# A change to a kernel

A Trainium2 kernel in raw Bass. Each change is traced through the code before it is run; then its result is given, and at the end why.

## The inputs

From the reference program:

~~~python
D_MODEL = 1024
BATCH = 1
SEQ = 256
DEPTH = 1
GRID_W = 64
CTX_LEN = 256
D_MIX = D_MODEL
CONV_CH = D_MIX // 2
CONV_WIDTH = 31
N_HEADS = 8
HEAD_DIM = (D_MIX - CONV_CH) // N_HEADS
ATTN_W = N_HEADS * HEAD_DIM
NA_ROWS = 8
NA_COLS = 16
QB_W = 16
KB_W = 32
N_EXPERTS = 16
D_EXPERT = 2048
EC_FACTOR = 2
N_MOD = 6
EPS = 1e-6
NEG_INF = -1e30
W_IN_COLS = 2 * CONV_CH + 3 * ATTN_W
DEPTH_2 = 2
CHUNK = 64
Q_BLOCK = 128
N_A_LAYERS = DEPTH_2 // 2
N_B_LAYERS = DEPTH_2 - N_A_LAYERS
NEG = -1e30
A_HEADS = 16
A_HEAD_DIM = D_MODEL // A_HEADS
IDX_HEADS = 8
IDX_DIM = 64
TOPK_MAX = 256
A_IN_COLS = A_HEADS * A_HEAD_DIM + 2 * A_HEAD_DIM + IDX_HEADS * IDX_DIM + IDX_DIM + IDX_HEADS
N_BUCKETS = 32
MAX_DISTANCE = 128
B_HEADS = 16
QK_NOPE = 64
QK_ROPE = 32
QK_DIM = QK_NOPE + QK_ROPE
V_DIM = 64
KV_LORA = 256
Q_LORA = 384
ROPE_THETA = 10000.0
D_FF = 4 * D_MODEL
_drawn_inputs = setup_inputs
def setup_inputs(seed=0):
    out = dict(first_inputs(seed))
    for name, value in second_inputs(seed + 1).items():
        if name != "x":
            out[name + "_2"] = value
    return out
def setup_inputs(seed=0):
    import zlib
    import numpy as np
    out = dict(_drawn_inputs(seed))
    spreads = {}
    factors = {'norm_mix_g': 3.491,
     'conv_b': 2.843,
     'conv_ln_g': 3.9,
     'conv_ln_b': 3.824,
     'rpb': 5.154,
     'norm_ffn_g': 2.805,
     'a_q_norm_2': 8.0,
     'a_k_norm_2': 8.0,
     'kv_norm_2': 8.0,
     'kv_lora_norm_2': 8.0,
     'k_norm_2': 8.0,
     'b_attn_norm_2': 8.0,
     'b_q_lora_norm_2': 8.0,
     'b_q_norm_2': 8.0}
    for name, (base, spread) in spreads.items():
        noise = np.random.default_rng([zlib.crc32(name.encode()), seed]).standard_normal(out[name].shape)
        drawn = base * np.exp(spread * noise) if base else spread * noise
        out[name] = jnp.asarray(drawn.astype(out[name].dtype))
    for name, factor in factors.items():
        out[name] = (out[name] * factor).astype(out[name].dtype)
    return out
~~~

## The kernel

This version passes the check below. Parts that the changes do not touch are left out, as marked.

~~~python
from contextlib import ExitStack
import numpy as np
import concourse.bass as bass
from concourse import mybir
F32 = mybir.dt.float32
F32R = mybir.dt.float32r
ALU = mybir.AluOpType
ACT = mybir.ActivationFunctionType
AX = mybir.AxisListType.X
P = 128
T = 256
NT = T // P
D = 1024
KD = D // P
# ... lines 15 to 17 left out
GRID_W = 64
CONV_CH = 512
TAPS = 31
PAD = TAPS // 2
NA_HEADS = 8
NA_ROWS, NA_COLS = 8, 16
HD = 64
RPB_R, RPB_C = 2 * NA_ROWS - 1, 2 * NA_COLS - 1
# ... lines 26 to 28 left out
CAP = 2 * T // N_EXP
# ... lines 30 to 37 left out
QK_NOPE, QK_ROPE, QK_DIM = 64, 32, 96
# ... lines 39 to 46 left out
C_ID, C_TRI, C_ONE, C_IOTA, C_COL, C_COS, C_SIN, C_REV, C_CHR, C_END = (
# ... lines 48 to 50 left out
V_CB, V_LG, V_LB, V_KVL, V_QL, V_AQ, V_AK, V_KN, V_QN, V_END = 72, 76, 80, 84, 86, 89, 90, 91, 92, 93
# ... lines 52 to 83 left out
class Banks:
    def __init__(self, full, free, chunk_used):
        self.full, self.free, self.chunk_used = full, free, chunk_used
        self.fills, self.signals, self.at, self.last, self.marks = [0] * 8, [0] * 8, {}, 7, {}
    def add(self, name, chunk=None, among=range(8)):
# ... lines 89 to 91 left out
        self.last = b
# ... lines 93 to 99 left out
    def filled(self, name):
        b, _, n, chunk = self.at[name]
        return (self.full[b], n) if chunk is None else (self.chunk_used, chunk + 1)
    def fill_sem(self, name):
        return self.full[self.at[name][0]]
    def drain_sem(self, name):
        return self.free[self.at[name][0]]
    def wait_free(self, eng, name):
        b, n, _, _ = self.at[name]
        if n:
            eng.wait_ge(self.free[b], n)
    def wait_all_free(self, eng, mark, among=range(8)):
# ... lines 112 to 116 left out
        self.eng, self.sem, self.n, self.turn = eng, sem, 0, 0
# ... lines 118 to 125 left out
def two_blocks(nc, I, out, rel_scratch):
    ctx = ExitStack()
    with ctx:
        def sb(name, shape, dtype=F32, scope=ctx):
            return scope.enter_context(nc.sbuf_tensor(name, shape, dtype))
        sems = {}
        def sem(name):
            if name not in sems:
                sems[name] = ctx.enter_context(nc.semaphore(name))
            return sems[name]
        REGIONS = {"ring": [SLOTS, SLOT], "xn": [NT, D], "feat": [4096], "big": [6144], "mid": [4096], "low": [4096],
                   "prob": [2048]}
        with ExitStack() as overlay:
            ring, xn, feat, big, mid, low, prob = (sb(n, [P] + w, scope=overlay) for n, w in REGIONS.items())
# ... lines 140 to 168 left out
        ident, tri, ones, reverse, chkmask_r = (con[:, c:c + P] for c in (C_ID, C_TRI, C_ONE, C_REV, C_CHR))
        iota, colmask = con[:, C_IOTA:C_IOTA + CAP], con[:, C_COL:C_COL + GRID_W]
        eps, warm = stat(1), stat(1)
        ctxt = cut(low, 0, NT, D)
        sg = cut(low, 2048, 4, T)
        acc = cut(low, 3072, 4, T)
        ytm = cut(low, 2048, NT, CONV_CH)
        g1bc, g2y = cut(low, 0, D), low[:, 1024:1536]
        mixT = cut(feat, 0, KD, T)
        bias = cut(big, 0, NT, NA_HEADS, T)
# ... lines 179 to 181 left out
        modrow = [prob[:, 0:512], big[:, 4608:5120], big[:, 4096:4608]]
        brow2 = big[:, 5632:6144]
        bias_row = [brow[:, 0, :], brow[:, 1, :], brow2]
        xnf = xn[:, :, :].rearrange("p t d -> p (t d)")
        qT1 = cut(xnf, 0, 4, T)
# ... lines 187 to 193 stand in the diff
        sgx, xsT, hid, hidT = low[:, 1536:2048], cut(low, 2048, KD, CAP), low[:, 2304:2816], cut(low, 2816, 4, P)
        S4, gst, ysb = low[:, 3328:3584], cut(low, 3584, NT, 4, CAP), prob[:, 1024:1536]
        affT, work16 = low[0:N_EXP, 3840:4096], prob[0:N_EXP, 1536:1792]
        hA = cut(prob, 0, KD, T)
# ... lines 198 to 228 left out
        def chunk(src):
# ... lines 230 to 234 left out
        proj = {}
# ... lines 236 to 306 left out
        chunk_used = sem("chunk_used")
        banks = Banks([sem(f"bank_full{b}") for b in range(8)], [sem(f"bank_free{b}") for b in range(8)], chunk_used)
        def group(*names, chunk=None, among=range(8)):
            for i, name in enumerate(names):
                banks.add(name, chunk if i == len(names) - 1 else None, among)
# ... lines 312 to 315 left out
        lower = range(4)
        group("a0", "a1", chunk=proj["a"], among=lower)
        group(*(f"cT{i}" for i in range(4)), among=range(4, 8))
        group("g0", among=lower)
        group("g1", chunk=proj["g"], among=lower)
        group("mod1", among=[6], chunk=mods[1, 3])
# ... lines 322 to 346 stand in the diff
                group(f"{name}0{n}")
            for n in range(2):
                group(f"{name}1{n}", chunk=cs[n])
        out_groups("wo", wo1)
        banks.mark("sums")
        group(*(f"x2T{i}" for i in range(4)), "lg", "ab2", "affT", "mkT", "pos", among=range(4))
        banks.mark("experts")
        group(*(f"hT{i}" for i in range(4)), among=range(6))
# ... lines 355 to 361 left out
        group("qiT0", "qiT1", "wi", "kiT", "kT", "ix0", "ix1", "ix2", "ix3", "ix4", "ix5",
              among=[b for b in unscored if b != held_back])
# ... lines 364 to 366 left out
        def pair_groups(pre, beside={}):
# ... lines 368 to 408 left out
        in_parts += ["ckvT", "dqT0", "dqT1"] + [f"m1T{i}" for i in range(4)]
        pool_split = [pa_c[3]] + wo2 + [first_mlp[0]] + wo3 + [first_mlp[1]]
        def high_no(n):
# ... lines 412 to 425 stand in the diff
        def bk(name):
            return bank[banks.bank(name)]
        GATE, UP, MISC, TURN = bank[0], bank[1], bank[2], bank[3]
# ... lines 429 to 432 left out
        norms = {n: tuple(stat(NT) for _ in range(3)) for n in ("rx", "rc", "r2", "rf", "ra", "rm0", "rb", "rm1", "rkv", "rq", "rkr")}
        half_ss = stat(NT * 2).rearrange("p (t d) -> p t d", t=NT)
        ra_eps = stat(NT)
        ln_st, ln_mv, ln_sd, ln_r = stat(2 * 6), stat(2 * 2), stat(2), stat(2)
# ... lines 437 to 441 left out
        at_m, at_s, at_r = (stat(8).rearrange("p (b h) -> p b h", b=4) for _ in range(3))
# ... lines 443 to 445 left out
        def _(sp):
            def stream(n, src, reuse=0, turn=0):
                if last_user(n, slot(n)):
                    sp.wait_ge(chunk_used, last_user(n, slot(n)) + turn)
                sp.dma_start(held_as(n, src), src).then_inc(slot_full[slot(n)], 16)
            sp.dma_start(ident, I["constants"][:, C_ID:C_ID + P]).then_inc(sem("ld_ident"), 16)
            sp.dma_start(x[:, :, :], I["x"][0].rearrange("(t p) d -> p t d", p=P)).then_inc(sem("ld_x"), 16)
# ... lines 453 to 456 left out
            sp.wait_ge(chunk_used, last_user(n, slot(n)))
            sp.dma_start(a_rows[0], chunks[n][:, 0:4, :]).then_inc(sem("a_first"), 16)
            stream(mods[0, 3], chunks[mods[0, 3]])
            sp.dma_start(a_rows[1], chunks[n][:, 4:8, :]).then_inc(slot_full[slot(n)], 16)
            sp.dma_start(ctxt, I["ctx"][0].rearrange("(t p) d -> p t d", p=P)).then_inc(sem("ld_ctx"), 16)
            sp.dma_start(con[:, C_TRI:C_END], I["constants"][:, C_TRI:C_END]).then_inc(sem("ld_con"), 16)
            for n in range(proj["a"] + 1, FIRST_EXP):
                stream(n, chunks[n])
            def expert_src(e, i):
                if i < 8:
                    w = I["w_gate" if i < 4 else "w_up"][0, e, 2 * P * (i % 4):2 * P * (i % 4 + 1), :]
                else:
                    w = I["w_down"][0, e, 4 * P * (i - 8):4 * P * (i - 7), :]
# ... lines 470 to 476 stand in the diff
            for i in range(PER_EXP):
                stream(FIRST_EXP + PER_EXP + i, expert_src(1, i))
            with sp.Fori(2, N_EXP) as e:
# ... lines 480 to 495 left out
            for t in range(NT):
                sp.wait_ge(sem("x_out"), t + 1)
                sp.dma_start(out[0, t * P:(t + 1) * P, :], x[:, t, :]).then_inc(sem("st_out"), 16)
            sp.wait_ge(sem("st_out"), 16 * NT)
        @block.gpsimd
        def _(pool):
# ... lines 502 to 506 left out
            def weights_low(n):
                width = width_of(n)
                pool.wait_ge(sem("w_high"), split_no(n) + 1)
# ... lines 510 to 522 stand in the diff
            low_a, raw_a, high_a = a_parts(1)
# ... lines 524 to 535 stand in the diff
            pool.wait_ge(sem("xf"), 2 * NT)
            pool.wait_ge(sem("rel_saved"), 16)
            pool.dma_start(strips, bass.AP(rel_scratch.tensor, 0, [[1, P], [REL, HEADS], [1, 384]]))\
                .then_inc(sem("ld_strips"), 16)
            pool.memset(low[:, 3072:3840], 0.0).then_inc(sem("pad_cleared"), 1)
# ... lines 541 to 564 left out
            def split_both(n):
# ... lines 566 to 568 left out
                pool.wait_ge(chunk_used, last_user(n, high_slot(n)))
                for part in range(8):
                    cs = slice(width * part, width * (part + 1))
                    pool.tensor_copy(high(n, 8 * width)[:, cs], loaded(n, 8 * width)[:, cs]).then_inc(sem("w_high_pool"), 1)
                    pool.wait_ge(sem("w_high_pool"), 8 * wo3.index(n) + part + 1)
# ... lines 574 to 576 left out
            for rows, at, after in ((kT3, C_MK, dq_c), (qT3, C_MQ, uq_c[1])):
                pool.wait_ge(chunk_used, after + 1)
# ... lines 579 to 584 left out
        def _(act):
# ... lines 586 to 614 left out
            def rms(name, src, junk, width, ready=None, tiles=range(NT)):
                ss, rs, _ = norms[name]
# ... lines 617 to 628 left out
            act.wait_ge(sem("eps"), 1)
# ... lines 630 to 650 left out
            def inputs_high(who, name):
                for i in range(4):
# ... lines 653 to 655 left out
                    for k in (2 * i, 2 * i + 1):
                        last = act.activation(hx[who][0][:, k, :], bk(f"{name}{i}")[:, (k % 2) * T:(k % 2 + 1) * T], ACT.Identity,
                                              bias=mvec(0, who, k), scale=A1[:, who, k:k + 1])
# ... lines 659 to 663 left out
            for half in range(2):
                act.wait_ge(*(loads(proj["a"]) if half else (sem("a_first"), 16)))
# ... lines 666 to 674 left out
            for dst, src in ((kn_bc, I["k_norm_2"].rearrange("(a d) -> a d", a=1)), (qn_bc, I["b_q_norm_2"])):
                act.dma_start(dst[:, :], src[:, QK_NOPE:].to_broadcast([P, QK_ROPE])).then_inc(sem("ld_kn"), 16)
# ... lines 677 to 682 left out
            weights_high(proj["k"])
            for i in range(2):
                act.wait_ge(*banks.filled(f"q{i}"))
                act.activation(qT1[:, 2 * i:2 * i + 2, :].rearrange("p a (t b) -> p (a t) b", t=NT)[:, :, ::-1],
                               bk(f"q{i}")[:, :].rearrange("p (a b) -> p a b", a=4), ACT.Copy, scale=HD ** -0.5).then_inc(banks.drain_sem(f"q{i}"), 1)
# ... lines 688 to 725 stand in the diff
                    act.wait_ge(sem(pre + "_max"), i + 1)
                    for h in range(heads):
                        last = act.activation(pexp[i % 3][:, h * n:(h + 1) * n], bk(f"{pre}S{i}")[:, h * n:(h + 1) * n],
                                              ACT.Exp, bias=at_m[:, i % 4, h:h + 1], scale=scale(i, h) if scale else 1.0,
                                              accum_out=at_s[:, i % 4, h:h + 1])
                    last.then_inc(banks.drain_sem(f"{pre}S{i}"), 1)
                def high_out(j):
                    rows, tokens = pair_rows(j)
                    act.wait_ge(*banks.filled(f"{pre}X{j}"))
                    act.activation(parts_out[0][:, rows, tokens],
                                   bk(f"{pre}X{j}")[:, 0:T].rearrange("p (a b) -> p a b", a=2), ACT.Copy).then_inc(sem(pre + "_hi"), 1)
                exp(0)
                for i in range(N_AT):
                    if i + 1 < N_AT:
                        exp(i + 1)
                    n = tile_step(i)[1] * 2 // P
                    act.wait_ge(*banks.filled(f"{pre}T{i}"))
                    act.activation(pT[i % 4][:, 0:n, :], bk(f"{pre}T{i}")[:, 0:n * P].rearrange("p (a b) -> p a b", a=n),
                                   ACT.Copy).then_inc(banks.drain_sem(f"{pre}T{i}"), 1)
                    if i >= 3 and i % 2:
                        high_out((i - 3) // 2)
# ... lines 747 to 757 stand in the diff
                    last = act.activation(mixT[:, m, :], bk(f"yT{i}")[:, (m % 2) * T:(m % 2 + 1) * T], ACT.Silu,
                                          bias=vT[:, V_LB + m:V_LB + m + 1], scale=vT[:, V_LG + m:V_LG + m + 1])
                last.then_inc(banks.drain_sem(f"yT{i}"), 1)
            def parts_high(name, dst, n=4, v=None):
                for i in range(n):
                    act.wait_ge(*banks.filled(f"{name}{i}"))
                    if v is None:
                        last = act.activation(dst[0][:, 2 * i:2 * i + 2, :],
# ... lines 766 to 771 left out
            def mlp_units(layer):
                n0 = 2 * N_FC * layer
                def units(c, turn=0):
                    for half in range(2):
                        if half == 0:
                            act.wait_ge(sem("ml_up"), turn + (N_FC * layer + c + 1))
                        else:
                            act.wait_ge(chunk_used, 2 * turn + (mlp_chunk(layer, c, False) + 1))
# ... lines 780 to 795 left out
            for i in (1, 3):
                act.wait_ge(*banks.filled(f"x2T{i}"))
                for k in (2 * i, 2 * i + 1):
                    last = act.activation(hA[:, k, :], bk(f"x2T{i}")[:, (k % 2) * T:(k % 2 + 1) * T], ACT.Identity,
                                          bias=B2[:, k:k + 1], scale=A2[:, k:k + 1])
                last.then_inc(banks.drain_sem(f"x2T{i}"), 1)
            act.wait_ge(sem("lg_max"), 1)
            for t in range(NT):
                last = act.activation(aff[:, t, :], bk("lg")[:, t * N_EXP:(t + 1) * N_EXP], ACT.Exp, bias=lg_m[:, t:t + 1],
                                      accum_out=lg_s[:, t:t + 1])
# ... lines 806 to 810 left out
            ss, rs, _ = norms["rf"]
            for t in range(NT):
                act.wait_ge(sem("ex_sum"), NT * (N_EXP - 1) + t + 1)
                for d in range(2):
                    act.activation(xn[:, t, 512 * d:512 * d + 512], SUM[2 * t + d][:, :], ACT.Square,
                                   accum_out=half_ss[:, t, d:d + 1]).then_inc(sem("rf_halves"), 1)
            for t in range(NT):
                act.wait_ge(sem("xf"), 2 * t + 2)
                z_ss, z_root, _ = norms["ra"]
# ... lines 820 to 905 left out
            for t in range(NT):
                last = act.activation(cut(prob, 1300, NT, QK_ROPE)[:, t, :], ckr[:, t, KV_LORA:], ACT.Square,
                                      accum_out=ss_kr[:, t:t + 1])
# ... lines 909 to 927 left out
            def query_latents(half, tiles):
                for t in tiles:
                    for m in range(2):
                        g, h = f"uq{t}{2 * half + m}", 8 * half + 4 * m
                        src = bk(g)[:, 0:4 * QK_DIM].rearrange("p (a b) -> p a b", a=4)
# ... lines 933 to 964 left out
        def _(pe):
# ... lines 966 to 970 left out
            def end(ins, name):
                ins.then_inc(chunk_used if banks.at[name][3] is not None else banks.fill_sem(name), 1)
# ... lines 973 to 1017 left out
            def mod_products(r, kp):
                n = mods[r, kp]
                need(n)
                if kp == 0:
                    banks.wait_free(pe, f"mod{r}")
                for kk in range(2):
                    k = 2 * kp + kk
                    for j in range(4):
                        last = pe.matmul(bk(f"mod{r}")[32 * j:32 * j + 32, :], sc[:, k, :],
                                         held(n, 2)[:, kk, 512 * j:512 * j + 512], start=(k == 0), stop=(k == KD - 1))
                used(last)
# ... lines 1029 to 1052 left out
            def feature_major(name, n, inputs):
# ... lines 1054 to 1056 left out
                for i, (m, h) in enumerate(tiles):
# ... lines 1058 to 1060 left out
                    for k in range(KD):
# ... lines 1062 to 1066 left out
                            if k % 2 == 0:
                                pe.wait_ge(*drained(f"xT{k // 2}"))
                        last = split_product(bk(g)[:, (i % 2) * T:(i % 2 + 1) * T],
                                             [w[:, k, m * P:(m + 1) * P] for w in split_as(n, KD, 512)],
# ... lines 1071 to 1076 stand in the diff
                if name != "v":
                    feature_major(name, proj[name], hx if name == "k" else hx[0:1])
# ... lines 1079 to 1084 stand in the diff
                elif name != "v":
                    mod_products(1, "gqkv".index(name))
            def mod_broadcast(i):
                n = (4, 5, 10, 11)[i]
                j = n % 4
# ... lines 1090 to 1129 stand in the diff
                    scores(i)
                def turn_out(j):
                    rows, tokens = pair_rows(j)
                    t = j // 4
                    pe.wait_ge(*drained(f"{pre}O{8 * t + rows.stop - 1}"))
# ... lines 1135 to 1141 left out
                for i in range(N_AT + 2):
                    if i + 2 < N_AT:
                        score_group(i + 2)
                    if i < N_AT:
                        n = tile_step(i)[1]
                        pe.wait_ge(*drained(f"{pre}S{i}"))
# ... lines 1148 to 1151 left out
                    if 0 < i <= N_AT:
                        pe.wait_ge(*drained(f"{pre}T{i - 1}"))
                        banks.wait_free(pe, f"{pre}O{i - 1}")
                        nb = tile_step(i - 1)[0] + 1
                        for h in range(2):
                            for b in range(nb):
                                last = pe.matmul(bk(f"{pre}O{i - 1}")[:, HD * h:HD * (h + 1)], pT[(i - 1) % 4][:, h * nb + b, :],
                                                 outputs(i - 1, h, b), start=(b == 0), stop=(b == nb - 1))
                        end(last, f"{pre}O{i - 1}")
                    if i >= 3 and i % 2:
                        turn_out((i - 3) // 2)
# ... lines 1163 to 1200 stand in the diff
                if ks[0] == 0:
                    pe.wait_ge(*drained("yT1"))
                for t in range(NT):
# ... lines 1204 to 1341 left out
            for g in range(6):
                t, n, heads = index_group(g)
# ... lines 1344 to 1348 left out
            def sa_scores(i):
                t, n, _ = tile_step(i)
# ... lines 1351 to 1483 left out
            def la_scores(i):
                t, n, _ = tile_step(i)
# ... lines 1486 to 1500 left out
        def _(dve):
            link = Link(dve, sem("dve_order"))
            def split(ap, a):
                return ap.rearrange("p (a b) -> p a b", a=a)
            def normed(name, dst, src, width, t):
                _, rs, rr = norms[name]
# ... lines 1507 to 1536 left out
            dve.memset(eps, EPS).then_inc(sem("eps"), 1)
# ... lines 1538 to 1550 left out
            def mod_row(r):
                dve.wait_ge(*banks.filled(f"mod{r}"))
                dve.wait_ge(sem("ld_brow"), 64)
                dve.tensor_tensor(modrow[r], bk(f"mod{r}")[:, :], bias_row[r], ALU.add)\
                    .then_inc(banks.drain_sem(f"mod{r}"), 1)
            def mod_columns(r):
                dve.wait_ge(*banks.filled(f"modT{r}"))
                src = bk(f"modT{r}")[:, :].rearrange("p (c j g) -> p c j g", c=4, j=4)[:, :, :, 0:2]
                dve.tensor_copy(modT[:, r, :, :, :], src).then_inc(banks.drain_sem(f"modT{r}"), 1)
# ... lines 1560 to 1608 left out
            def conv(i):
# ... lines 1610 to 1612 left out
                def tap(b, j, out):
                    m = 2 * i + b
                    dve.wait_ge(sem("conv_tap"), n0 + 2 * j + (b - 1))
                    dve.scalar_tensor_tensor(out=out, in0=vpad[:, m, bass.ds(j, T)], scalar=cw[:, m, bass.ds(j, 1)],
                                             in1=run[b], op0=ALU.mult, op1=ALU.add).then_inc(sem("conv_tap"), 1)
                for b in range(2):
                    m = 2 * i + b
                    dve.tensor_scalar(run[b], vpad[:, m, 0:T], cw[:, m, 0:1], vT[:, V_CB + m:V_CB + m + 1],
                                      ALU.mult, ALU.add).then_inc(sem("conv_tap"), 1)
# ... lines 1622 to 1630 left out
            dve.wait_ge(sem("conv_tap"), 4 * TAPS)
            def broadcast_row(i):
                dve.wait_ge(*banks.filled(f"bc{i}"))
                rows = slice(0, P) if i < 2 else slice(64 * (i - 2), 64 * (i - 1))
                dst = g1bc[:, 512 * i:512 * (i + 1)] if i < 2 else g2y[rows, :]
                dve.tensor_copy(dst, bk(f"bc{i}")[rows, :]).then_inc(banks.drain_sem(f"bc{i}"), 1)
            def conv_moments():
                for t in range(NT):
                    dve.wait_ge(*banks.filled(f"yc{t}"))
                    last = dve.bn_stats(ln_st[:, 6 * t:6 * t + 6], bk(f"yc{t}")[:, :])
                link(last)
                for t in range(NT):
                    last = dve.bn_aggr(ln_mv[:, 2 * t:2 * t + 2], ln_st[:, 6 * t:6 * t + 6])
                last.then_inc(sem("ln_var"), 1)
            def conv_normed():
                dve.wait_ge(sem("ln_sd"), 1)
                link(dve.reciprocal(ln_r, ln_sd))
                for t in range(NT):
                    dve.tensor_scalar(ytm[:, t, :], bk(f"yc{t}")[:, :], ln_mv[:, 2 * t:2 * t + 1], ln_r[:, t:t + 1],
# ... lines 1650 to 1691 stand in the diff
                    s = split(bk(f"{pre}S{i}")[:, 0:2 * n], 2)
                    dve.wait_ge(*banks.filled(f"{pre}S{i}"))
                    if add_biases:
                        add_biases(i, s)
                    last = dve.tensor_reduce(at_m[:, i % 4, :], s, AX, ALU.max, negate=True)
                    if scales:
                        link(last)
                        last = dve.tensor_tensor(at_m[:, i % 4, :], at_m[:, i % 4, :], scales(i), ALU.mult)
                    last.then_inc(sem(pre + "_max"), 1)
                def output(i):
                    dve.wait_ge(*drained(f"{pre}S{i}"))
                    link(dve.reciprocal(at_r[:, i % 4, :], at_s[:, i % 4, :]))
                    dve.wait_ge(*banks.filled(f"{pre}O{i}"))
                    first = HD * head_at(i, 0)
                    dve.tensor_tensor(split(token_out[:, i // 8, first:first + 2 * HD], 2), split(bk(f"{pre}O{i}")[:, 0:2 * HD], 2),
                                      at_r[:, i % 4, :].unsqueeze(2).to_broadcast([P, 2, HD]), ALU.mult)                        .then_inc(banks.drain_sem(f"{pre}O{i}"), 1)
                def low_out(j):
                    rows, tokens = pair_rows(j)
                    dve.wait_ge(sem(pre + "_hi"), j + 1)
# ... lines 1711 to 1714 left out
                for i in range(N_AT):
                    if i + 1 < N_AT:
                        maxima(i + 1)
                    if i:
                        output(i - 1)
                    if i >= 4 and i % 2 == 0:
                        low_out((i - 4) // 2)
                    if between:
                        between(i)
# ... lines 1724 to 1749 stand in the diff
                dve.wait_ge(*drained(name))
            scale_vector(A2[:, :], 4, 0, V_FFN)
            for j in range(2):
# ... lines 1753 to 1776 left out
            dve.tensor_reduce(lg_m, split(bk("lg")[:, 0:NT * N_EXP], NT), AX, ALU.max, negate=True).then_inc(sem("lg_max"), 1)
            dve.wait_ge(*drained("lg"))
            link(dve.reciprocal(lg_r, lg_s))
            dve.tensor_tensor(aff, aff, lg_r.unsqueeze(2).to_broadcast([P, NT, N_EXP]), ALU.mult).then_inc(sem("aff"), 1)
# ... lines 1781 to 1787 left out
            def take_largest(values, rest, m8, rounds):
                for r in rounds:
                    src = rest if r else values
# ... lines 1791 to 1905 left out
            def index_sum(g):
                t, n, heads = index_group(g)
# ... lines 1908 to 1949 left out
            def sa_bias(i, s):
                t, n, _ = tile_step(i)
# ... lines 1952 to 1964 left out
            def gained_low(n, gain, ks):
                if ks[0] == 0:
                    dve.wait_ge(sem("w_high"), high_no(n) + 1)
                w, hi, lo = held_as(n, chunks[n]), *split_as(n, KD, width_of(n) // KD)
# ... lines 1969 to 1973 left out
            def mlp(layer, done, norm=None):
                parts_low(f"m{layer}T", hA2, v=V_MLP + KD * layer)
                def units(c, blocks=0):
                    for half in range(2):
                        dve.wait_ge(sem("ml_relu"), 2 * blocks + (2 * N_FC * layer + 2 * c + half + 1))
                        r = relu_sb[half]
                        hi, lo = (u[:, 2 * half:2 * half + 2, :].rearrange("p a b -> p (a b)") for u in uT[c % 3])
# ... lines 1981 to 2090 left out
            def query_turn(part):
                if part:
                    dve.wait_ge(sem("q3"), 1)
                qr = Q3[:, :, hn * part:hn * part + hn, QK_NOPE:]
# ... lines 2095 to 2148 left out
~~~

## The check

Each version is built for the chip and then run in the instruction-level simulator with its race detector on. The run must end, and the outputs must be finite and agree with the reference within bounds. A version can fail by a data race, a semaphore race, a deadlock, NaN or inf, wrong values, a read of memory that it has not written, or a refusal by the build. The simulator fills memory that was never written with NaN and refuses most reads of bytes that still belong to an earlier tile.

## Change 1, to the kernel above

~~~diff
--- before.py
+++ after.py
@@ -187,7 +187,11 @@
         kT1 = cut(mid, 0, 4, 512)
         v1 = cut(mid, 2048, 4, 512)
         browf = brow[:, :, :].rearrange("p a b -> p (a b)")
-        pexp = [browf[:, 512 * i:512 * i + 512] for i in (0, 2, 1)]
+        pexp = [browf[:, 512 * i:512 * i + 512] for i in range(3)]
+        na_p = [pexp[0], pexp[2], xnf[:, 1024:1536], pexp[1]]
+        SPAN = (T // GRID_W - 1) * RPB_C + GRID_W
+        bias_at = [(0, 0, NA_HEADS, prob[:, 512:512 + NA_HEADS * SPAN]), (1, 0, 4, xnf[:, 1024:1024 + 4 * SPAN]),
+                   (1, 4, 4, low[:, 2048:2048 + 4 * SPAN])]
         pT = [cut(prob, 512 * i, 4, P) for i in range(4)]
         tmp = low[:, 1536:2048]
         G, Gw, gfin = cut(big, 4096, NT, 512), cut(big, 5120, NT, 512), cut(prob, 0, D)
@@ -322,25 +326,30 @@
         group("q0", "q1", chunk=proj["q"], among=lower)
         group("k0", "k1", "k2", "k3", chunk=proj["k"], among=lower)
         V_ORDER = (2, 3, 0, 1)
-        group(*(f"v{i}" for i in V_ORDER), chunk=proj["v"], among=lower)
+        group(*(f"v{i}" for i in V_ORDER[0:3]), among=lower)
+        group("yc0", "yc1", among=[4, 5])
+        group(f"v{V_ORDER[3]}", chunk=proj["v"], among=lower)
         N_AT = 16
-        MODS_AT = (2, 5, 8, 11)
-        def attention_groups(pre, n, among=range(8), beside={}):
-            group(f"{pre}S0", f"{pre}S1", among=among)
-            for i in range(n + 1):
-                if i + 2 < n:
-                    group(f"{pre}S{i + 2}", among=among)
-                if i < n:
-                    group(f"{pre}T{i}", among=among)
-                if i:
-                    group(f"{pre}O{i - 1}", among=among)
-                for name, b in beside.get(i, ()):
-                    group(name, among=[b] if b else among)
-        TURN1, ROW0, ROW1, CONV_TURN, TURN2, ROWS23 = 1, 3, 5, 12, 13, 15
+        N_NA = NT * NA_HEADS // 2
+        MODS_AT = (1, 3, 5)
+        TURN1, ROW0, ROW1, LAST_TURN = 0, 1, 2, 7
         group("mod2", among=[7], chunk=mods[2, 3])
-        attention_groups("na", N_AT, range(6), {
-            TURN1: [("modT1", 6)], ROW0: [("bc0", 6)], ROW1: [("bc1", 6)], CONV_TURN: [("yc0", None), ("yc1", None)],
-            TURN2: [("modT2", 6)], ROWS23: [("bc2", 6), ("bc3", 7)]})
+        def na_score_groups(j):
+            for h in range(2):
+                group(f"naS{j}{h}", among=[2 * (j % 2) + h])
+        na_score_groups(0)
+        na_score_groups(1)
+        for j in range(N_NA + 1):
+            if j < N_NA:
+                for h in range(2):
+                    group(f"naT{j}{h}", among=[4 + h])
+            if j:
+                group(f"naO{j - 1}", among=[4])
+            if j + 2 < N_NA:
+                na_score_groups(j + 2)
+            for name, b in {TURN1: [("modT1", 6)], ROW0: [("bc0", 6)], ROW1: [("bc1", 6)],
+                            LAST_TURN: [("modT2", 6), ("bc2", 7), ("bc3", 0)]}.get(j, ()):
+                group(name, among=[b])
         group("yT0", "yT1")
         def out_groups(name, cs):
             for n in range(2):
@@ -412,14 +421,10 @@
             return split_no(n) - (0 if n < FIRST_EXP else sum(m < n for m in wo3))
         def hi_out(name):
             return sem("hi_out"), in_parts.index(name) + 1
-        def local_step(i):
-            return i // 8, 2 * T, 1
         def tile_step(i):
             return i // 8, P * (i // 8 + 1), 2
-        def na_out(i):
-            t, h = i // 8, i % 8
-            p0 = HD * (h % 2)
-            return (mixT[p0:p0 + HD, 4 + h // 2, t * P:(t + 1) * P][:, ::-1], bk(f"naO{i}")[p0:p0 + HD, 0:P])
+        def na_pair(j):
+            return j // 4, j % 4
         def drained(name):
             b, n, _, _ = banks.at[name]
             return banks.free[b], n + 1
@@ -470,7 +475,7 @@
                 return w.rearrange("(p k) n -> p k n", p=P)
             for i in range(PER_EXP):
                 if slot(FIRST_EXP + i) in (X_MID, X_BIG):
-                    sp.wait_ge(*banks.filled(f"naO{N_AT - 1}"))
+                    sp.wait_ge(*banks.filled(f"naO{N_NA - 1}"))
                 if slot(FIRST_EXP + i) == X_FEAT:
                     sp.wait_ge(chunk_used, wo1[1] + 1)
                 stream(FIRST_EXP + i, expert_src(0, i))
@@ -510,13 +515,13 @@
                 pool.tensor_tensor(low_part(n, width), loaded(n, width), high(n, width).bitcast(F32), ALU.subtract)\
                     .then_inc(sem("w_low_in"), 1)
             rpb = I["rpb"]
-            def bias_rows(qr):
-                for h in range(NA_HEADS):
-                    p0 = GRID_W * (1 - qr % 2)
-                    src = bass.AP(rpb.tensor, (h * RPB_R + NA_ROWS - 1 - qr) * RPB_C + NA_COLS - GRID_W,
-                                  [[1, GRID_W], [RPB_C, T // GRID_W], [1, GRID_W]])
-                    dst = bias[p0:p0 + GRID_W, qr // 2, h, :].rearrange("p (r c) -> p r c", c=GRID_W)
-                    pool.dma_start(dst, src).then_inc(sem("ld_bias"), 16)
+            def bias_rows(t, h0, n, dst):
+                for odd in range(2):
+                    qr = 2 * t + odd
+                    p0 = GRID_W * (1 - odd)
+                    src = bass.AP(rpb.tensor, (h0 * RPB_R + NA_ROWS - 1 - qr) * RPB_C + NA_COLS - GRID_W,
+                                  [[1, GRID_W], [RPB_R * RPB_C, n], [1, SPAN]])
+                    pool.dma_start(dst[p0:p0 + GRID_W, :].rearrange("p (h c) -> p h c", c=SPAN), src).then_inc(sem("ld_bias"), 16)
             def a_parts(half):
                 return [half_of(v(proj["a"], SLOT), half) for v in (low_part, loaded, high)]
             pool.wait_ge(sem("w_high"), 1)
@@ -524,12 +529,11 @@
             pool.tensor_tensor(low_a, raw_a, high_a.bitcast(F32), ALU.subtract).then_inc(sem("w_low_in"), 1)
             for name in "gqk":
                 weights_low(proj[name])
-            pool.wait_ge(chunk_used, proj["g"] + 1)
-            bias_rows(0)
-            bias_rows(1)
+            pool.wait_ge(sem("rc_root"), NT)
+            pool.wait_ge(*drained("a1"))
+            for part in bias_at:
+                bias_rows(*part)
             weights_low(proj["v"])
-            bias_rows(2)
-            bias_rows(3)
             pool.wait_ge(*banks.filled("lg"))
             gf = I["norm_final_g"].rearrange("(a d) -> a d", a=1)
             pool.dma_start(gfin, gf.to_broadcast([P, D])).then_inc(sem("ld_gfin"), 16)
@@ -688,38 +692,38 @@
             weights_high(proj["v"])
             act.wait_ge(sem("rel_saved"), 16)
             for dst, name, order in ((kT1, "k", range(4)), (v1, "v", V_ORDER)):
+                if name == "v":
+                    act.wait_ge(sem("ln_var"), 1)
+                    act.activation(ln_sd, ln_mv.rearrange("p (t a) -> p t a", t=2)[:, :, 1], ACT.Sqrt, bias=eps)\
+                        .then_inc(sem("ln_sd"), 1)
                 for i in order:
                     act.wait_ge(*banks.filled(f"{name}{i}"))
                     if name == "v":
                         act.wait_ge(*banks.filled("v3"))
                     act.activation(dst[:, i, :], bk(f"{name}{i}")[:, :], ACT.Copy)\
                         .then_inc(banks.drain_sem(f"{name}{i}"), 1)
-            def attend(pre, step, out, signal, last_exp=None):
-                def exp(i):
-                    _, n, heads = step(i)
-                    act.wait_ge(sem(pre + "_max"), i + 1)
-                    for h in range(heads):
-                        last = act.activation(pexp[i % 3][:, h * n:(h + 1) * n], bk(f"{pre}S{i}")[:, h * n:(h + 1) * n],
-                                              ACT.Exp, bias=at_m[:, i % 4, h:h + 1], accum_out=at_s[:, i % 4, h:h + 1])
-                    last.then_inc(banks.drain_sem(f"{pre}S{i}"), 1)
-                def output(i):
-                    dst, src = out(i)
-                    act.wait_ge(*banks.filled(f"{pre}O{i}"))
-                    act.activation(dst, src, ACT.Copy).then_inc(signal(i), 1)
-                exp(0)
-                for i in range(N_AT):
-                    if i + 1 < N_AT:
-                        exp(i + 1)
-                        if i + 2 == N_AT and last_exp:
-                            last_exp()
-                    _, n, heads = step(i)
-                    n = heads * n // P
-                    act.wait_ge(*banks.filled(f"{pre}T{i}"))
-                    act.activation(pT[i % 4][:, 0:n, :], bk(f"{pre}T{i}")[:, 0:n * P].rearrange("p (a b) -> p a b", a=n),
-                                   ACT.Copy).then_inc(banks.drain_sem(f"{pre}T{i}"), 1)
-                    if i:
-                        output(i - 1)
-                output(N_AT - 1)
+            def attend_local():
+                def exps(j):
+                    for h in range(2):
+                        act.wait_ge(sem("na_max"), 2 * j + h + 1)
+                        act.activation(na_p[2 * (j % 2) + h], bk(f"naS{j}{h}")[:, :], ACT.Exp, bias=at_m[:, j % 4, h:h + 1],
+                                       accum_out=at_s[:, j % 4, h:h + 1]).then_inc(banks.drain_sem(f"naS{j}{h}"), 1)
+                def output(j):
+                    t, c = na_pair(j)
+                    act.wait_ge(*banks.filled(f"naO{j}"))
+                    act.activation(mixT[:, 4 + c, t * P:(t + 1) * P][:, ::-1], bk(f"naO{j}")[:, 0:P], ACT.Copy)\
+                        .then_inc(banks.drain_sem(f"naO{j}"), 1)
+                exps(0)
+                for j in range(N_NA):
+                    if j + 1 < N_NA:
+                        exps(j + 1)
+                    for h in range(2):
+                        act.wait_ge(*banks.filled(f"naT{j}{h}"))
+                        act.activation(pT[2 * (j % 2) + h], bk(f"naT{j}{h}")[:, :].rearrange("p (a b) -> p a b", a=4),
+                                       ACT.Copy).then_inc(banks.drain_sem(f"naT{j}{h}"), 1)
+                    if j:
+                        output(j - 1)
+                output(N_NA - 1)
             def attend_pairs(pre, parts_out, between=None, scale=None):
                 def exp(i):
                     _, n, heads = tile_step(i)
@@ -747,11 +751,7 @@
                     if between:
                         between(i)
                 high_out(7)
-            def conv_deviation():
-                act.wait_ge(sem("ln_var"), 1)
-                act.activation(ln_sd, ln_mv.rearrange("p (t a) -> p t a", t=2)[:, :, 1], ACT.Sqrt, bias=eps)\
-                    .then_inc(sem("ln_sd"), 1)
-            attend("na", local_step, na_out, lambda i: banks.drain_sem(f"naO{i}"), conv_deviation)
+            attend_local()
             for i in range(2):
                 act.wait_ge(*banks.filled(f"yT{i}"))
                 for m in (2 * i, 2 * i + 1):
@@ -1071,6 +1071,13 @@
                                              [v[:, k, :] for v in h], k == 0, k == KD - 1)
                     if i % 2 == 1:
                         end(last, g)
+            def conv_turn():
+                pe.wait_ge(sem("conv_tap"), 4 * TAPS)
+                for t in range(NT):
+                    banks.wait_free(pe, f"yc{t}")
+                    for m in range(4):
+                        last = pe.transpose(bk(f"yc{t}")[:, m * P:(m + 1) * P], acc[:, m, t * P:(t + 1) * P], ident)
+                    end(last, f"yc{t}")
             for name in "agqkv":
                 if name == "k":
                     pe.wait_ge(*drained("cT3"))
@@ -1079,6 +1086,8 @@
                 else:
                     need_split(proj["v"])
                     for i in V_ORDER:
+                        if i == V_ORDER[3]:
+                            conv_turn()
                         token_major_split(f"v{i}", hx[i // 2], split_as(proj["v"], KD, 512), (i % 2) * P, 512)
                 if name == "a":
                     turn_tokens(ctxt, "cT", ready="rc_xn")
@@ -1090,40 +1099,44 @@
                 banks.wait_free(pe, f"bc{i}")
                 end(pe.matmul(bk(f"bc{i}")[:, :], ones[32 * j:32 * j + 1, :], modrow[n // 4][32 * j:32 * j + 1, :],
                               start=True, stop=True), f"bc{i}")
-            def conv_turn():
-                pe.wait_ge(sem("conv_tap"), 4 * TAPS)
-                for t in range(NT):
-                    banks.wait_free(pe, f"yc{t}")
-                    for m in range(4):
-                        last = pe.transpose(bk(f"yc{t}")[:, m * P:(m + 1) * P], acc[:, m, t * P:(t + 1) * P], ident)
-                    end(last, f"yc{t}")
-            def attend(pre, step, scores, outputs, between=None):
-                def score_group(i):
-                    banks.wait_free(pe, f"{pre}S{i}")
-                    _, n, heads = step(i)
-                    for h in range(heads):
-                        q, k = scores(i, h)
-                        last = pe.matmul(bk(f"{pre}S{i}")[:, h * n:(h + 1) * n], q, k, start=True, stop=True)
-                    end(last, f"{pre}S{i}")
-                score_group(0)
-                score_group(1)
+            def attend_local(between):
+                def scores(j):
+                    t, c = na_pair(j)
+                    for h in range(2):
+                        banks.wait_free(pe, f"naS{j}{h}")
+                    for h in range(2):
+                        p0 = HD * h
+                        end(pe.matmul(bk(f"naS{j}{h}")[:, :], qT1[p0:p0 + HD, c, t * P:(t + 1) * P], kT1[p0:p0 + HD, c, :],
+                                      start=True, stop=True), f"naS{j}{h}")
+                def outputs(j):
+                    t, c = na_pair(j)
+                    for h in range(2):
+                        pe.wait_ge(*drained(f"naT{j}{h}"))
+                    banks.wait_free(pe, f"naO{j}")
+                    for b in range(4):
+                        for h in range(2):
+                            n = HD * (2 * c + h)
+                            last = pe.matmul(bk(f"naO{j}")[HD * h:HD * (h + 1), 0:P], v1[:, b, n:n + HD], pT[2 * (j % 2) + h][:, b, :],
+                                             start=(b == 0), stop=(b == 3))
+                    end(last, f"naO{j}")
+                scores(0)
+                scores(1)
                 mod_products(1, 3)
-                for i in range(N_AT + 1):
-                    if i + 2 < N_AT:
-                        score_group(i + 2)
-                    if i < N_AT:
-                        _, n, heads = step(i)
-                        pe.wait_ge(sem(pre + "_probs"), i + 1)
-                        banks.wait_free(pe, f"{pre}T{i}")
-                        for b in range(heads * n // P):
-                            last = pe.transpose(bk(f"{pre}T{i}")[:, b * P:(b + 1) * P], pexp[i % 3][:, b * P:(b + 1) * P], ident)
-                        end(last, f"{pre}T{i}")
-                    if i:
-                        pe.wait_ge(*drained(f"{pre}T{i - 1}"))
-                        banks.wait_free(pe, f"{pre}O{i - 1}")
-                        end(outputs(i - 1), f"{pre}O{i - 1}")
-                    if between:
-                        between(i)
+                mod_products(2, 0)
+                for j in range(N_NA + 1):
+                    if j < N_NA:
+                        for h in range(2):
+                            pe.wait_ge(sem("na_probs"), 2 * j + h + 1)
+                            banks.wait_free(pe, f"naT{j}{h}")
+                            for b in range(4):
+                                last = pe.transpose(bk(f"naT{j}{h}")[:, b * P:(b + 1) * P],
+                                                    na_p[2 * (j % 2) + h][:, b * P:(b + 1) * P], ident)
+                            end(last, f"naT{j}{h}")
+                    if j:
+                        outputs(j - 1)
+                    if j + 2 < N_NA:
+                        scores(j + 2)
+                    between(j)
             def attend_pairs(pre, scores, outputs, token_out, order, between=None):
                 def score_group(i):
                     banks.wait_free(pe, f"{pre}S{i}")
@@ -1163,38 +1176,27 @@
                     if between:
                         between(i)
             pe.wait_ge(sem("ld_con"), 16)
-            def na_scores(i, _):
-                h, p0 = i % 8, HD * (i % 2)
-                return qT1[p0:p0 + HD, h // 2, (i // 8) * P:(i // 8 + 1) * P], kT1[p0:p0 + HD, h // 2, :]
             pe.wait_ge(*drained("q1"))
             pe.wait_ge(*drained("k3"))
             pe.wait_ge(*drained("v3"))
-            def na_outputs(i):
-                h, (_, out_at) = i % 8, na_out(i)
-                for b in range(4):
-                    last = pe.matmul(out_at, v1[:, b, HD * h:HD * (h + 1)], pT[i % 4][:, b, :], start=(b == 0), stop=(b == 3))
-                return last
-            def na_between(i):
-                if i == TURN1:
+            def na_between(j):
+                if j == TURN1:
                     mod_turn(1)
-                if i in MODS_AT:
-                    mod_products(2, MODS_AT.index(i))
-                if i == ROW0:
+                if j in MODS_AT:
+                    mod_products(2, 1 + MODS_AT.index(j))
+                if j == ROW0:
                     mod_broadcast(0)
-                if i == ROW1:
+                if j == ROW1:
                     mod_broadcast(1)
-                if i == CONV_TURN:
-                    conv_turn()
-                if i == TURN2:
+                if j == LAST_TURN:
                     mod_turn(2)
-                if i == ROWS23:
                     mod_broadcast(2)
                     mod_broadcast(3)
-            attend("na", local_step, na_scores, na_outputs, na_between)
+            attend_local(na_between)
             pe.wait_ge(*drained("yc0"))
             pe.wait_ge(*drained("yc1"))
             turn_tokens(ytm, "yT", 2)
-            pe.wait_ge(*drained(f"naO{N_AT - 1}"))
+            pe.wait_ge(*drained(f"naO{N_NA - 1}"))
             for c in wo1:
                 need(c)
             for ks in ((4, 5, 6, 7), (0, 1, 2, 3)):
@@ -1650,42 +1652,43 @@
                                       ALU.subtract, ALU.mult).then_inc(banks.drain_sem(f"yc{t}"), 1)
             dve.wait_ge(sem("ld_con"), 16)
             dve.wait_ge(sem("ld_bias"), 16 * NA_HEADS * T // GRID_W)
-            for t in range(NT):
-                v = bias[:, t, :, :].rearrange("p h (r c) -> p (h r) c", c=GRID_W)
-                last = dve.tensor_tensor(v, v, colmask.unsqueeze(1).to_broadcast([P, 32, GRID_W]), ALU.add)
+            rows_of = T // GRID_W
+            dve.wait_ge(sem("chunk_used"), proj["g"] + 1)
+            for t, h0, n, held_rows in bias_at:
+                windows = bass.AP(held_rows.tensor, held_rows.offset, [held_rows.ap[0], [SPAN, n], [RPB_C, rows_of], [1, GRID_W]])
+                last = dve.tensor_tensor(bias[:, t, h0:h0 + n, :].rearrange("p h (r c) -> p h r c", c=GRID_W), windows,
+                                         colmask.unsqueeze(1).unsqueeze(1).to_broadcast([P, n, rows_of, GRID_W]), ALU.add)
             link(last)
-            def attend(pre, step, add_biases, out=None, between=None):
-                def maxima(i):
-                    _, n, heads = step(i)
-                    s = split(bk(f"{pre}S{i}")[:, 0:heads * n], heads)
-                    dve.wait_ge(*banks.filled(f"{pre}S{i}"))
-                    add_biases(i, s)
-                    dve.tensor_reduce(at_m[:, i % 4, 0:heads], s, AX, ALU.max, negate=True).then_inc(sem(pre + "_max"), 1)
-                def probabilities(i):
-                    _, n, heads = step(i)
-                    dve.wait_ge(*drained(f"{pre}S{i}"))
-                    r = at_r[:, i % 4, 0:heads]
-                    link(dve.reciprocal(r, at_s[:, i % 4, 0:heads]))
-                    for h in range(heads):
-                        p = pexp[i % 3][:, h * n:(h + 1) * n]
-                        last = dve.tensor_scalar(p, p, r[:, h:h + 1], None, ALU.mult)
-                    last.then_inc(sem(pre + "_probs"), 1)
-                def low_outputs(i):
-                    dve.wait_ge(sem(pre + "_hi"), i + 1)
-                    hi, src = out(i, 0)
-                    dve.tensor_tensor(out(i, 1)[0], src, hi.bitcast(F32), ALU.subtract).then_inc(banks.drain_sem(f"{pre}O{i}"), 1)
-                maxima(0)
-                for i in range(N_AT):
-                    if i + 1 < N_AT:
-                        maxima(i + 1)
-                    probabilities(i)
-                    if out and i >= 2:
-                        low_outputs(i - 2)
-                    if between:
-                        between(i)
-                if out:
-                    low_outputs(N_AT - 2)
-                    low_outputs(N_AT - 1)
+            conv_moments()
+            conv_normed()
+            def attend_local(between):
+                def maximum(j, h):
+                    t, c = na_pair(j)
+                    s = bk(f"naS{j}{h}")
+                    dve.wait_ge(*banks.filled(f"naS{j}{h}"))
+                    link(dve.tensor_tensor(s[:, 0:T], s[:, 0:T], bias[:, t, 2 * c + h, :], ALU.add))
+                    dve.tensor_reduce(at_m[:, j % 4, h:h + 1], s[:, :], AX, ALU.max, negate=True).then_inc(sem("na_max"), 1)
+                def probabilities(j, h):
+                    dve.wait_ge(*drained(f"naS{j}{h}"))
+                    r, p = at_r[:, j % 4, h:h + 1], na_p[2 * (j % 2) + h]
+                    link(dve.reciprocal(r, at_s[:, j % 4, h:h + 1]))
+                    dve.tensor_scalar(p, p, r, None, ALU.mult).then_inc(sem("na_probs"), 1)
+                for h in range(2):
+                    maximum(0, h)
+                for j in range(N_NA):
+                    if j == 0:
+                        maximum(1, 0)
+                        probabilities(0, 0)
+                        probabilities(0, 1)
+                        mod_row(1)
+                        maximum(1, 1)
+                    else:
+                        for h in range(2):
+                            if j + 1 < N_NA:
+                                maximum(j + 1, h)
+                        for h in range(2):
+                            probabilities(j, h)
+                    between(j)
             def attend_pairs(pre, add_biases, token_out, parts_out, between=None, scales=None):
                 def maxima(i):
                     _, n, _ = tile_step(i)
@@ -1724,26 +1727,17 @@
                 output(N_AT - 1)
                 low_out(6)
                 low_out(7)
-            def na_bias(i, s):
-                link(dve.tensor_tensor(s[:, 0, 0:T], s[:, 0, 0:T], bias[:, i // 8, i % 8, :], ALU.add))
-            def na_between(i):
-                if i == TURN1 - 1:
-                    mod_row(1)
-                if i == TURN1 + 1:
+            def na_between(j):
+                if j == TURN1 + 1:
                     mod_columns(1)
-                if i == ROW0 + 1:
+                if j == ROW0 + 1:
                     broadcast_row(0)
-                if i == ROW1 + 1:
+                if j == ROW1 + 1:
                     broadcast_row(1)
-                if i == MODS_AT[3] + 1:
+                if j == MODS_AT[2] + 1:
                     mod_row(2)
-                if i == CONV_TURN + 1:
-                    conv_moments()
-                if i == TURN2 + 1:
-                    mod_columns(2)
-                if i == N_AT - 1:
-                    conv_normed()
-            attend("na", local_step, na_bias, between=na_between)
+            attend_local(na_between)
+            mod_columns(2)
             broadcast_row(2)
             broadcast_row(3)
             for name in ("modT1", "modT2"):
~~~

### Trace

1. The hunks in order.
   - Views: `pexp` is reordered; `na_p`, `SPAN` and `bias_at` are new. `bias_at` lies over `prob`, `xnf` and `low`.
   - Groups: `v` is split around `yc0`/`yc1` in banks 4 and 5. The `na` groups become per-pair `naS{j}{h}` (banks 0 to 3), `naT{j}{h}` (4, 5) and `naO{j}` (4). `modT*` and `bc*` go to banks 6, 7 and 0.
   - Helpers: `na_pair` replaces `local_step` and `na_out`.
   - sp: the wait becomes `naO{N_NA - 1}`.
   - Pool: `bias_rows(t, h0, n, dst)` issues DMAs that increment `ld_bias`. The waits before it change.
   - act: the `ln_sd` square root moves before the `v` copies; `attend_local` is new.
   - pe: `conv_turn` moves before the last `v` group; `attend_local` is new and `na_between` is rewritten.
   - dve: the bias is built from windows, the conv moments come earlier, and `attend_local` is new.

2. Views. `SPAN = (256 // 64 - 1) * 31 + 64 = 157`. The `prob` part ends at 512 + 8·157 = 1768 of 2048. The `xnf` part ends at 1024 + 628 = 1652 of 2048, and the `low` part at 2048 + 628 = 2676 of 4096. All three fit. `modrow[0]` is `prob[:, 0:512]`, so the first part starts just past it.

3. DRAM bounds of `rpb`, which holds 8·15·31 = 3720 elements.
   - For (t=0, h0=0, n=8, qr=0) the offset is 7·31 + 16 − 64 = 169. The last element is 169 + 63 + 7·465 + 156 = 3643, inside.
   - For qr=3, h0=0 the offset is 4·31 − 48 = 76, not negative.
   - For qr=2, h0=4 the offset is 65·31 − 48 = 1967, and the last element is 1967 + 63 + 3·465 + 156 = 3581, inside.

   Each destination is 64 partitions by n rows of 157, which matches the source counts [64, n, 157].

4. Does the count of bias loads still match its wait? The increment is `pool.dma_start(dst[p0:p0 + GRID_W, :].rearrange(...), src).then_inc(sem("ld_bias"), 16)`. It sits in `for odd in range(2)`, with no loop over heads now: one DMA carries n heads.
   - The caller is `for part in bias_at: bias_rows(*part)`, with three parts.
   - After part 0 the semaphore can reach 32, after part 1 it can reach 64, and after part 2 it can reach 96.
   - There are six DMAs, so the ceiling is 6·16 = 96.

   The waiter is an unchanged context line on the vector engine: `dve.wait_ge(sem("ld_bias"), 16 * NA_HEADS * T // GRID_W)`. It evaluates left to right as 16·8·256 // 64 = 512.

   In the earlier code `bias_rows(0)` to `bias_rows(3)` each ran eight head DMAs, so 4·8·16 = 512, exactly that wait. The old constant therefore counted one DMA per head and query row, and all of those DMAs are replaced. The Trainium skill's DMA page says a DMA adds its completion increment as its engines' data lands; one with increment 16 never adds more than 16. So 96 is final and 512 is not reached.

5. Could another increment supply the missing 416? The four old `bias_rows` calls are removed by the diff, and no other printed line increments `ld_bias`. The old sum equalled the wait with nothing left over, so an extra source in the left-out lines would have made the old wait pass before the bias had landed. The printed lines leave the wait unsatisfied.

6. What stands behind the blocked wait? On the dve stream, `conv_moments()`, `conv_normed()` and `attend_local(na_between)` all follow it.
   - `conv_moments` is the producer of `ln_var`, so `act.wait_ge(sem("ln_var"), 1)` before the `v` copies blocks act.
   - With act stopped there, the `v` banks are not drained, and pe stops at `pe.wait_ge(*drained("v3"))` at the latest.
   - sp then cannot pass `sp.wait_ge(*banks.filled(f"naO{N_NA - 1}"))`, and Pool stops at `pool.wait_ge(*banks.filled("lg"))` at the latest.

   No engine can raise `ld_bias` further, since Pool has already issued all six loads. The output store is not reached.

7. Would the new order close a cycle without this count? `conv_turn` on pe waits for `conv_tap` at `4 * TAPS`, which dve reaches before the bias wait. `yc0` and `yc1` use banks 4 and 5, apart from the `v` banks 0 to 3. The act wait on `ln_var` comes before draining v2, v3 and v0, yet pe needs only those three filled before it turns the conv. No second cycle appears.

8. Attention banks. PE's order at trip j is T(j,0), T(j,1), O(j−1), S(j+2).
   - At j=0 the transposes go to banks 4 and 5. At j=1 the transposes follow, then O0 in bank 4 after `drained("naT00")`; `wait_free` on `naO0` waits for `naT10` to be copied out.
   - At j=7, O6 is issued and no scores follow. At j=8 only O7 remains.
   - The group declarations make the same sequence.

   The output pair writes partitions 0 to 63 and 64 to 127 of one bank, with interleaved starts. The Trainium skill's PSUM page says groups in different quadrants of one bank are independent, so the second `start` does not spoil the first head.

9. Operands of the new bias add. `windows` has partition plus [157, n], [31, 4], [1, 64], three free dims, reading at most (n−1)·157 + 93 + 63 in its row, inside each part. The output view and the colmask broadcast have the same shape [P, n, 4, 64]. One SBUF output and two SBUF inputs from partition 0 are legal.

10. Is there an earlier fault? The loads go into `low[:, 2048:2676]`, which `sg` also covers, after `pool.wait_ge(*drained("a1"))`; part 1 goes into `xnf` after `rc_root`. The last readers of `sg`, and the signaller of `rc_root`, are in left-out lines, so a race there is neither shown nor excluded. It would be only a possibility.

11. Weighing. The count of 96 against 512 is met on every schedule, because dve passes that line before any attention work. The unseen orderings of step 10 rank below it. The forecast is a hang: dve waits for `ld_bias` for ever and act, pe, sp and Pool wait behind it.

Verdict before the run: it deadlocks (chance of passing: 3 in 100).

### Result

The version deadlocked.

~~~text
DeadlockException: Deadlock detected!
simulate(): machine quiescent with 41 timeline(s) still parked — deadlock:
  core 0 I-2213: parked on SemWait { wait: SyncWait { sync_type: semaphore, id: 118, ant_name: Some("bank_free0"), wait_mode: sem_ge_imm, wait_value: Some(6), wait_reg: None }, receive_overhead_ns: 29 }
  core 0 I-2230: parked on Devic
~~~

## Trying a fix

Step 4 found it: six loads bring `ld_bias` to 96, while the vector engine waits for 512. The cut message names only `bank_free0` at 6; that is likely a downstream wait for a bank drain, as in step 6. The repair must make the wait count `bias_at`'s DMAs.

~~~diff
--- before.py
+++ after.py
@@ -1652,5 +1652,5 @@
                                       ALU.subtract, ALU.mult).then_inc(banks.drain_sem(f"yc{t}"), 1)
             dve.wait_ge(sem("ld_con"), 16)
-            dve.wait_ge(sem("ld_bias"), 16 * NA_HEADS * T // GRID_W)
+            dve.wait_ge(sem("ld_bias"), 16 * 2 * len(bias_at))
             rows_of = T // GRID_W
             dve.wait_ge(sem("chunk_used"), proj["g"] + 1)
~~~

The wait becomes 16·2·3 = 96, the full increment of all six loads, so every part has landed before it is read. The conv moments can then release act and the `v` banks. The traced bank order closes no second cycle. The remaining risk is what the hang hid: overlays on `low`, `xnf` or `prob` whose last users are left out, and the hand-built windows. These look ordered, so a pass is likely. Chance of passing: 88 in 100.

The patched version passed the check.

The pass confirms that the wait's count was the fault and that 96 is reached; the patched version was not run on a chip. The patch cures it: 96 is still the full total of the six loads, so nothing of the change is given up. The tie of `bank_free0` at 6 to a bank drain on the blocked path was a guess, marked likely; the run does not show which line was parked there.

## Why change 1 failed

The deciding rule is the code's arithmetic: a wait for at least a count passes only if the increments issued can add up to it. Before the change, one load per head and query row supplied exactly the count of the unchanged wait. The Trainium skill's hang page lists unsatisfiable semaphore waits as a cause of kernel hangs, so a chip would hang too (not run).

The trace in hindsight. Step 4 decided it, and step 6 holds in following the block to act and the `v` banks. Beside step 7: each `v` copy on act waits for `v3` and also for its own group through `banks.filled(f"{name}{i}")`, so v2, v3, v0 and v1 are all awaited. Step 7's conclusion stands, since the patched version keeps that order and ran to its end. Its "`v1` takes the fourth lower bank" rested on the left-out body of `add` and is false: `v1` goes to bank 0, the bank of `v0`. The race doubt of step 10 rested on left-out lines; the patched version keeps those accesses, and the simulator's race detector reported nothing there.

To carry over. When a change alters how many increments a semaphore gets, as when several DMAs are merged into fewer, recount the increments that the semaphore can reach and compare them with every wait on it, including waits in unchanged lines on other engines.
